# A change to a kernel

A Trainium2 kernel in raw Bass for eight cores. Each change is traced through the code before it is run; then its result is given, and at the end why.

## The inputs

From the reference program:

~~~python
D_MODEL = 1024
BATCH = 2
SEQ = 8192
DEPTH = 2
EPS = 1e-6
NEG_INF = -1e30
CHUNK = 128
A_GROUPS = 4
A_WIDTH = D_MODEL
A_GROUP_DIM = A_WIDTH // A_GROUPS
B_WIDTH = D_MODEL
POOL_WINDOWS = (2, 4, 8, 16)
B_GROUPS = len(POOL_WINDOWS)
B_GROUP_DIM = B_WIDTH // B_GROUPS
MIX0_IN = 3 * A_WIDTH + 2 * B_WIDTH
MIX0_OUT = A_WIDTH + B_WIDTH
N_HEADS = 16
N_KV_HEADS = 4
HEAD_DIM = 64
GQA_GROUP = N_HEADS // N_KV_HEADS
C_WIDTH = N_HEADS * HEAD_DIM
KV_WIDTH = N_KV_HEADS * HEAD_DIM
MIX1_IN = 2 * C_WIDTH + 2 * KV_WIDTH
WINDOW = 128
ATTN_BLOCK = 128
ROPE_THETA = 500000.0
ROT_DIM = HEAD_DIM // 4
kernel_name = "hybrid_gmlp_pool_swa_encoder"
def setup_inputs(seed: int = 0) -> dict:
    key = jax.random.key(seed)
    ks = jax.random.split(key, 16)
    f32 = jnp.float32
    nrm = lambda k, shp, sc: jax.random.normal(k, shp, f32) * sc
    return {
        "x": nrm(ks[0], (BATCH, SEQ, D_MODEL), 1.0),
        "norm_0": 1.0 + nrm(ks[1], (D_MODEL,), 0.05),
        "w_in_0": nrm(ks[2], (D_MODEL, MIX0_IN), D_MODEL ** -0.5),
        "a_v_norm_0": 1.0 + nrm(ks[3], (A_WIDTH,), 0.05),
        "a_spatial_w_0": nrm(ks[4], (A_GROUPS, CHUNK, CHUNK), CHUNK ** -0.5),
        "a_spatial_b_0": 1.0 + nrm(ks[5], (A_GROUPS, CHUNK), 0.1),
        "b_group_w_0": nrm(ks[6], (B_GROUPS, B_GROUP_DIM, B_GROUP_DIM), B_GROUP_DIM ** -0.5),
        "b_scale_0": 1.0 + nrm(ks[7], (B_WIDTH,), 0.05),
        "w_out_0": nrm(ks[8], (MIX0_OUT, D_MODEL), MIX0_OUT ** -0.5),
        "norm_1": 1.0 + nrm(ks[9], (D_MODEL,), 0.05),
        "w_in_1": nrm(ks[10], (D_MODEL, MIX1_IN), D_MODEL ** -0.5),
        "sink_1": nrm(ks[11], (N_HEADS,), 0.5),
        "w_out_1": nrm(ks[12], (C_WIDTH, D_MODEL), C_WIDTH ** -0.5),
        "final_norm": 1.0 + nrm(ks[13], (D_MODEL,), 0.05),
    }
~~~

## The kernel

This version passes the check below. Parts that the changes do not touch are left out, as marked.

~~~python
import collections
import itertools
import numpy as np
import concourse.bass as bass
import concourse.mybir as mybir
from concourse.bass_utils import run_bass_kernel_spmd
from concourse.alu_op_type import AluOpType as ALU
AF = mybir.ActivationFunctionType
F32 = mybir.dt.float32
BF16 = mybir.dt.bfloat16
SBUF_LO = 16512
SBUF_HI = 229344
D = 1024
# ... lines 14 to 20 left out
KB = (6, 7, 4, 5, 2, 3, 0, 1)
# ... lines 22 to 27 left out
    def wait_ge(self, sem, v):
        if self.seen.get(id(sem), 0) < v:
            self.seen[id(sem)] = v
            self.e.wait_ge(sem, v)
class Groups:
    def __init__(self):
# ... lines 34 to 37 left out
        self.bank = {}
        self.before = {}
        self.holder = {}
    def add(self, banks, *name):
        self.n += 1
        self.of[name] = self.n
        self.kinds[name[0]] += 1
        self.nth[name] = self.kinds[name[0]]
        self.bank[name] = banks[0]
        self.before[name] = sorted({self.holder[b] for b in banks if b in self.holder}, key=lambda k: self.of[k])
        for b in banks:
            self.holder[b] = name
    def __getitem__(self, name):
        return self.of[name]
def numbers():
    G = Groups()
    ring = itertools.count()
    def r8(*name):
        G.add([next(ring) % 8], *name)
    def r2(*name):
        G.add([4 + next(ring) % 2], *name)
# ... lines 59 to 105 left out
    for t in range(4):
        r8('kv', t)
    r8('m', 4)
    for t in range(4, 14):
        r8('kv', t)
# ... lines 111 to 120 left out
    G.add([6], 'kr', 3)
    G.add([7], 'kr', 4)
    for i in range(1, 17):
        P, odd = (i - 1) // 2, (i - 1) % 2
        nxt, prev = P + 1 < 8, P > 0
        G.add([0, 1, 2, 3], 'sc', i, 1)
        if i > 14:
            r2('gt', i, i - 15)
        elif not odd and nxt:
            r2('rq', P + 1, 0)
        if i > 1:
            G.add([6, 7], 'av', i - 1, 0)
        if odd and i < 16:
            r2('gt', i, 0)
            r2('gt', i, 1)
# ... lines 136 to 148 stand in the diff
            r2('fn', P - 2)
        if i > 1:
            G.add([6, 7], 'av', i - 1, 1)
        if odd and prev:
# ... lines 153 to 162 stand in the diff
            r2('kv', 16)
            r2('kv', 17)
        elif i == 15:
            r2('gt', 16, 0)
        elif not odd:
            r2('gt', i, 0)
# ... lines 169 to 181 stand in the diff
    def din(name, shape):
        return nc.dram_tensor(name, list(shape), F32, kind="ExternalInput").ap()
    d_xt = din("xt", [128, 8 * NTOK])
    d_xh = din("xh", [128, 8, 16])
    d_wv = din("w_v", [128, 2, 8, 512])
    d_uga = din("w_uga", [8, 128, 2, 8, 128])
    d_bxT = din("w_bxT", [128, 4, 2, 1024])
    d_wg = din("w_g", [128, 4, 2, 256])
    d_gb = din("w_gb", [8, 128, 8, 128])
    d_wo = din("w_o", [8, 128, 16, 128])
    d_wst = din("wsT", [128, 4, 128])
    d_bbc = din("b_bc", [128, 4, 128])
    d_cols = din("cols", [128, 5, 8])
    d_edge = din("edge", [128, 4, 2, 8])
    d_wk = din("w_k", [128, 2, 8, 128])
    d_wvv = din("w_vv", [128, 8, 256])
    d_wq = din("w_q", [128, 2, 4, 8, 128])
    d_wgt = din("w_gt", [128, 2, 8, 512])
    d_wo1 = din("w_o1", [128, 8, 8, 128])
# ... lines 201 to 206 stand in the diff
        n0, w = CH[c]
        return d_xt[:, 8 * n0:8 * (n0 + w)].rearrange("p (k n) -> p k n", k=8)
    def at(name, shape, dtype, off):
        size = int(np.prod(shape[1:])) * (4 if dtype == F32 else 2)
        assert SBUF_LO + off + size <= SBUF_HI, (name, SBUF_LO + off + size - SBUF_HI)
        return nc.alloc_sbuf_tensor_at(name, list(shape), dtype, offset=SBUF_LO + off)
    HT = at("HT", [128, 8, NTOK], BF16, 0)
    HTH = at("HTH", [128, 8, 16], BF16, 36864)
# ... lines 215 to 220 left out
    BSW = at("BSW", [128, 8], F32, C0 + 192)
# ... lines 222 to 264 left out
    L = 37120
# ... lines 266 to 270 left out
    QR = [at(f"QR{i}", [128, 4, 256], BF16, L + 43328 + 4096 * i) for i in range(2)]
    QN = [at(f"QN{i}", [128, 4, 256], BF16, L + 45376 + 4096 * i) for i in range(2)]
    SG = [at(f"SG{i}", [128, D], BF16, L + 51520 + 2048 * i) for i in range(3)]
    Y1 = [at(f"Y1{i}", [128, D], BF16, L + 57664 + 2048 * i) for i in range(2)]
    ON = [at(f"ON{i}", [128, 512], F32, L + 61760 + 2048 * i) for i in range(2)]
    TT = [at(f"TT{i}", [128, 512], F32, L + 65856 + 2048 * i) for i in range(2)]
    RW = [at("RW0", [128, 512], F32, L + 69952), at("RW1", [128, 512], F32, Z + 26752)]
    XR = [at(f"XR{i}", [128, 8, 256], F32, (Z, Z + 8192, P1)[i]) for i in range(3)]
# ... lines 279 to 292 stand in the diff
    w_g = sem("w_g")
    w_gb = [sem(f"w_gb{i}") for i in range(4)]
    w_o = [sem(f"w_o{i}") for i in range(8)]
    xo_in = [sem(f"xo_in{i}") for i in range(2)]
    x1_kept = [sem(f"x1_kept{c}") for c in range(5)]
    w_k, w_vv = sem("w_k"), sem("w_vv")
    w_q = [sem(f"w_q{i}") for i in range(2)]
# ... lines 300 to 306 left out
    pe_grp = sem("pe_grp")
    ones_set, eps_set, mhalf_set, gvh_done, bsw_done, esk_exp, esk_done, vv_ones = (
        sem(n) for n in ("ones_set", "eps_set", "mhalf_set", "gvh_done", "bsw_done", "esk_exp", "esk_done", "vv_ones"))
# ... lines 310 to 314 left out
        sem(n) for n in ("u_gelu", "g_tanh", "g_done", "m_done", "mu_done", "ya_done"))
    wx_act, wx_dve = sem("wx_act"), sem("wx_dve")
    bx_lo, bx_done, pool_sum, p_done, sgf_done, yb_done = (
        sem(n) for n in ("bx_lo", "bx_done", "pool_sum", "p_done", "sgf_done", "yb_done"))
    x1_done, sqf_done, acc_done, rs1_done, h1_done = (
        sem(n) for n in ("x1_done", "sqf_done", "acc_done", "rs1_done", "h1_done"))
# ... lines 321 to 324 left out
    den_done, rd_done, on_done, y_done = sem("den_done"), sem("rd_done"), sem("on_done"), sem("y_done")
    ln_first, y_last = sem("ln_first"), sem("y_last")
    yt_last = [sem(f"yt_last{h}") for h in range(2)]
    xt_done, sqt_done, rst_done, oft_done, t_ln = (
        sem(n) for n in ("xt_done", "sqt_done", "rst_done", "oft_done", "t_ln"))
    x2_done, sq2_done, acc2_done, rs2_done, of_done = (
        sem(n) for n in ("x2_done", "sq2_done", "acc2_done", "rs2_done", "of_done"))
# ... lines 332 to 338 stand in the diff
        if name in ROT:
            return rmul_done, ROT[name]
        return frees[name[0]], N.nth[name]
    def bank(*name):
        return PS[:, N.bank[name], :]
    ROT = {('kr', 0): 1, ('kr', 1): 2, ('rq', 0, 0): 3, ('rq', 0, 1): 4, ('kr', 2): 5, ('kr', 3): 6, ('kr', 4): 7}
    for P in range(1, 8):
# ... lines 346 to 353 left out
    def sp_program(sp):
        def x_part(q, i, k0, k1):
            n0, w, c, a = PARTS[q]
            d = d_xt[:, 8 * CH[c][0]:8 * (CH[c][0] + CH[c][1])].rearrange("p (k n) -> p k n", k=8)
            sp.e.dma_start(out=XC[c % 2][:, k0:k1, a:a + w], in_=d[:, k0:k1, a:a + w]).then_inc(x_in[q][i], 16)
        for i in range(4):
            x_part(0, i, 2 * i, 2 * i + 2)
        sp.e.dma_start(out=COLS[:], in_=d_cols[:, :, :]).then_inc(c_cols, 16)
        sp.wait_ge(w_v[1], 16)
# ... lines 363 to 365 left out
        sp.e.dma_start(out=XH[:], in_=d_xh[:, :, :]).then_inc(c_xh, 16)
        sp.e.dma_start(out=BBC[:], in_=d_bbc[:, :, :]).then_inc(c_bbc, 16)
        sp.e.dma_start(out=EDGE[:], in_=d_edge[:, :, :, :]).then_inc(c_edge, 16)
        sp.e.dma_start(out=ESK[:], in_=d_sink[:, :]).then_inc(c_sink, 16)
        for q in (3, 4, 5):
            sp.wait_ge(h_done, (8, 24, 32)[q - 3])
            for i in range(2):
                x_part(q, i, 4 * i, 4 * i + 4)
        def x_again(c):
            w = CH[c][1]
            sp.e.dma_start(out=XO[c % 2][:, :, 0:w], in_=chunk_in(c)).then_inc(xo_in[c % 2], 16)
        sp.wait_ge(pe_grp, N['x', 7, 5])
        x_again(1)
        sp.wait_ge(p_done, 16)
        x_again(0)
        def rot_chunk(c):
            n0, w = CH[c]
            sp.e.dma_start(out=TK[c][:, :, :], in_=d_rot[:, :, n0:n0 + w]).then_inc(tk_in[c], 16)
        for c in range(5):
            n0, w = CH[c]
            a, b = max(n0, 128), min(n0 + w, 2176)
            if c == 4:
                sp.wait_ge(pe_grp, N['o', 4, 7])
                for k in range(5):
                    rot_chunk(k)
            sp.wait_ge(x1_done, 8 * (c + 1))
            sp.e.dma_start(out=xs[:, :, a:b], in_=XO[c % 2][:, :, a - n0:b - n0]).then_inc(x1_kept[c], 16)
            if c + 2 < 5:
                sp.wait_ge(x1_kept[c], 16)
                sp.wait_ge(h1_done, 8 * (c + 1))
                x_again(c + 2)
        def rot_pair(P):
            n0 = 128 + 256 * P
            sp.e.dma_start(out=TB[P % 2][:, :, :], in_=d_rot[:, :, n0:n0 + 256]).then_inc(tb_in[P % 2], 16)
        def x1_pair(P):
            n0 = 128 + 256 * P
            for c in range(5):
                if CH[c][0] < n0 + 256:
                    sp.wait_ge(x1_kept[c], 16)
            sp.e.dma_start(out=XR[xr(P)][:, :, :], in_=xs[:, :, n0:n0 + 256]).then_inc(xr_in[xr(P)], 16)
        def y_across(i):
            P, a = (i - 1) // 2, (i - 1) % 2
            sp.wait_ge(y_done, 2 * i)
            if P > 1:
# ... lines 410 to 422 stand in the diff
            sp.e.dma_start(out=out[7, :, 4 * half:4 * half + 4, a * 128:(a + 1) * 128],
                           in_=XR[2][:, 4 * half:4 * half + 4, a * 128:(a + 1) * 128]).then_inc(out_done[1], 16)
        def store(P):
            sp.wait_ge(of_done, 8 * (P + 1))
            sp.e.dma_start(out=out[P], in_=XR[P % 2][:, :, :]).then_inc(out_done[P % 2], 16)
        rot_pair(0)
        rot_pair(1)
        sp.wait_ge(h1_done, 40)
        sp.wait_ge(x1_kept[4], 16)
        x1_pair(0)
        x1_pair(1)
        for i in range(2, 17):
            P, odd = (i - 1) // 2, (i - 1) % 2
            if (not odd or P == 0) and P + 2 < 8:
                sp.wait_ge(rot_done, ROT['rq', P, 1])
                rot_pair(P + 2)
            if i == 15:
                sp.wait_ge(pe_grp, N['nq', 7, 1])
                x1_pair(7)
            if odd and 1 < P < 7:
                store(P - 2)
            y_across(i - 1)
# ... lines 445 to 452 stand in the diff
            for half in range(2):
                store_tile(i, half)
        sp.wait_ge(out_done[0], 64)
        sp.wait_ge(out_done[1], 48 + 64)
    def pool_program(pool):
        pool.e.memset(ONES[:], 1.0 / D).then_inc(ones_set, 1)
        pool.e.memset(EPSC[:], EPS).then_inc(eps_set, 1)
# ... lines 460 to 467 left out
        pool.e.dma_start(out=WST[:], in_=d_wst[:, :, :]).then_inc(c_wst, 16)
# ... lines 469 to 472 left out
        for t in range(18):
# ... lines 474 to 479 left out
            pool.e.tensor_scalar(out=st, in0=st, scalar1=EPS, scalar2=None, op0=ALU.add).then_inc(v_mean, 1)
# ... lines 481 to 504 left out
        pool.e.dma_start(out=MK[:], in_=d_mk[:, :, :, :]).then_inc(c_mk, 16)
# ... lines 506 to 520 left out
        for c in range(5):
# ... lines 522 to 525 left out
            pool.e.tensor_tensor(out=a, in0=SQF[0][:, 0:w], in1=SQF[1][:, 0:w], op=ALU.add).then_inc(acc_done, 1)
            for f in range(2, 7):
                pool.wait_ge(sqf_done, 8 * c + f + 1)
                pool.wait_ge(acc_done, 7 * c + f - 1)
                pool.e.tensor_tensor(out=a, in0=a, in1=SQF[f % 2][:, 0:w], op=ALU.add).then_inc(acc_done, 1)
# ... lines 531 to 538 left out
            pool.e.tensor_tensor(out=ACCB[c % 2][:, 0:w], in0=a, in1=SQF[1][:, 0:w], op=ALU.add).then_inc(acc_done, 1)
# ... lines 540 to 550 left out
        def k_rotate(c):
# ... lines 552 to 559 left out
            pool.e.tensor_tensor(out=KR[:, n0:n0 + w], in0=ra, in1=rw, op=ALU.add).then_inc(rot_done, 1)
# ... lines 561 to 567 left out
        def q_add(P, h):
# ... lines 569 to 571 left out
            if P > 1:
                pool.wait_ge(pe_grp, N['sc', 2 * P - 2, 2])
            pool.e.tensor_tensor(out=QR[P % 2][:, 2 * h:2 * h + 2, :].rearrange("p h n -> p (h n)"),
                                 in0=RA[n % 2][:], in1=RW[n % 2][:], op=ALU.add).then_inc(rot_done, 1)
        def y_part(i, h):
# ... lines 577 to 581 left out
            pool.e.tensor_tensor(out=Y1[i % 2][:, h * 512:(h + 1) * 512], in0=ON[h][:],
                                 in1=SG[i % 3][:, h * 512:(h + 1) * 512], op=ALU.mult).then_inc(y_done, 1)
        def squares_01(P):
# ... lines 585 to 587 left out
            pool.e.tensor_tensor(out=ACC[:], in0=SQF[0][:], in1=SQF[1][:], op=ALU.add).then_inc(acc2_done, 1)
        def squares_of(P, k):
            pool.wait_ge(sq2_done, 4 * P + k + 1)
            pool.wait_ge(acc2_done, 4 * P + k - 1)
            pool.e.tensor_tensor(out=ACC[:], in0=ACC[:], in1=SQF[k % 2][:], op=ALU.add).then_inc(acc2_done, 1)
        def squares_end(P):
            pool.wait_ge(acc2_done, 4 * P + 3)
            pool.wait_ge(pe_grp, N['fn', P - 2] if P > 1 else N['m', 3 + P])
            pool.e.tensor_tensor(out=ACCB[P % 2][:, 0:256], in0=ACC[:, 0:256], in1=ACC[:, 256:512],
                                 op=ALU.add).then_inc(acc2_done, 1)
# ... lines 598 to 607 left out
        for i in range(1, 17):
            P, odd = (i - 1) // 2, (i - 1) % 2
            if odd:
# ... lines 611 to 619 left out
            else:
                if P + 1 < 8:
                    q_sin(P + 1, 0)
                if i > 1:
                    y_part(i - 1, 0)
                if P + 1 < 8:
                    q_add(P + 1, 0)
                    q_sin(P + 1, 1)
                if i > 1:
# ... lines 629 to 634 stand in the diff
            for i in range(2):
                act.wait_ge(x_in[q][i if q == 0 else 0], 16)
                if q > 1:
                    act.wait_ge(pe_grp, N['n', q - 2])
                act.e.activation(out=SQ[q % 2][:, 2 * i:2 * i + 2, 0:w], in_=XC[c % 2][:, 2 * i:2 * i + 2, a:a + w],
                                 func=AF.Square).then_inc(sq_act, 1)
        def rstd(r, p, n, ln_done, done):
            act.wait_ge(eps_set, 1)
# ... lines 643 to 645 left out
        def norm_x(q):
# ... lines 647 to 650 left out
            rstd(RS[q % 2][:, 0:w], bank('n', q)[:, 0:w], q + 1, n_ln, rs_done)
        def v_part(t, nb):
            act.wait_ge(pe_grp, N['v', t, nb])
            act.e.activation(out=VB[:, t, nb * 512:(nb + 1) * 512], in_=bank('v', t, nb),
# ... lines 655 to 687 left out
        for b in range(8):
            if b == 7:
                for fb in range(8):
                    act.wait_ge(pe_grp, N['f', fb, 0])
                    act.e.activation(out=WX[:, fb, 0:512], in_=bank('f', fb, 0), func=AF.Identity).then_inc(wx_act, 1)
            for c in range(5):
# ... lines 694 to 698 left out
                act.e.activation(out=UC[n % 2][:, 0:w], in_=bank('u', b, c)[:, 0:w],
# ... lines 700 to 703 left out
                act.e.activation(out=TG[n % 2][:, 0:w], in_=bank('g', b, c)[:, 0:w], func=AF.Tanh,
                                 scale=0.5).then_inc(g_tanh, 1)
        def rows(k):
# ... lines 707 to 712 left out
            sc = BSW[:, KB[k]:KB[k] + 1]
            for c in range(5):
                n0, w = CH[c]
                act.wait_ge(pe_grp, N['x', k, c])
                act.e.activation(out=r[:, 8 + n0:8 + n0 + w], in_=bank('x', k, c)[:, 0:w], func=AF.Identity,
                                 scale=sc).then_inc(bx_done, 1)
            act.wait_ge(pe_grp, N['x', k, 5])
            act.e.activation(out=r[:, 0:8], in_=bank('x', k, 5)[:, 0:8], func=AF.Identity, scale=sc).then_inc(bx_lo, 1)
            act.e.activation(out=r[:, NTOK + 8:NTOK + 16], in_=bank('x', k, 5)[:, 8:16], func=AF.Identity,
                             scale=sc).then_inc(bx_done, 1)
        def gates(k):
            for c in range(5):
# ... lines 725 to 729 left out
                act.e.activation(out=SGF[n % 3][:, 0:w], in_=bank('y', k, c)[:, 0:w], func=AF.Silu).then_inc(
# ... lines 731 to 738 left out
        def norm_1(c):
# ... lines 740 to 744 left out
            rstd(RS[c % 2][:, 0:w], bank('m', c)[:, 0:w], c + 1, m_ln, rs1_done)
# ... lines 746 to 757 left out
        def value(t):
            act.wait_ge(pe_grp, N['kv', t])
            act.e.activation(out=VV[:, t, :, 0:64], in_=bank('kv', t)[:, 0:256].rearrange("p (g d) -> p g d", g=4),
                             func=AF.Identity).then_inc(vv_done, 1)
        def key(c):
            n0, w = CH[c]
            act.wait_ge(pe_grp, N['kn', c])
            act.e.activation(out=KN[:, n0:n0 + w], in_=bank('kn', c)[:, 0:w], func=AF.Identity).then_inc(kn_done, 1)
        def query(P, h):
            act.wait_ge(pe_grp, N['nq', P, h])
            if P > 1:
                act.wait_ge(pe_grp, N['sc', 2 * P - 2, 2])
            act.e.activation(out=QN[P % 2][:, 2 * h:2 * h + 2, :].rearrange("p h n -> p (h n)"),
                             in_=bank('nq', P, h), func=AF.Identity).then_inc(nq_done, 1)
        def exps(i, j):
            act.wait_ge(pe_grp, N['sc', i, j])
            if i > 2:
                act.wait_ge(pe_grp, N['av', i - 2, 1])
            act.e.activation(out=PR[i % 2][:, j, :, :].rearrange("p h q -> p (h q)"),
                             in_=PS[:, 0:4, :].rearrange("p b n -> p (b n)"), func=AF.Exp,
                             scale=0.125).then_inc(exp_done, 1)
        def gate(i, nb):
            n = 2 * (i - 1) + nb
            act.wait_ge(pe_grp, N['gt', i, nb])
            if n > 1:
                act.wait_ge(sg_done, n - 1)
            act.e.activation(out=TT[nb][:], in_=bank('gt', i, nb), func=AF.Tanh, scale=0.5).then_inc(gt_tanh, 1)
        def square(P, k):
            s = 4 * P + k
            act.wait_ge(x2_done, s + 1)
            if s > 1:
                act.wait_ge(acc2_done, 4 * P + 1 if k > 1 else 4 * (P - 1) + 2 + k)
            else:
                act.wait_ge(acc_done, 35)
            act.e.activation(out=SQF[k % 2][:].rearrange("p (h n) -> p h n", h=2),
                             in_=XR[P % 2][:, 2 * k:2 * k + 2, :], func=AF.Square).then_inc(sq2_done, 1)
        def norm_2(P):
            act.wait_ge(pe_grp, N['fn', P])
            act.wait_ge(h1_done, 40)
            if P > 1:
                act.wait_ge(of_done, 8 * (P - 1))
            rstd(RS[P % 2][:, 0:256], bank('fn', P)[:, 0:256], P + 1, f_ln, rs2_done)
# ... lines 800 to 807 left out
        act.wait_ge(c_sink, 16)
# ... lines 809 to 811 left out
        for i in range(1, 17):
            P, odd = (i - 1) // 2, (i - 1) % 2
            if i < 3:
                act.wait_ge(rot_done, ROT['kr', 1] if i == 1 else ROT['kr', 4])
            exps(i, 1)
            if odd:
                if i < 16:
# ... lines 819 to 833 stand in the diff
                else:
                    value(16)
                    value(17)
            elif i == 15:
                gate(15, 0)
                exps(15, 0)
                gate(15, 1)
                exps(15, 2)
                gate(16, 0)
            else:
                exps(i, 0)
# ... lines 845 to 849 left out
                if P > 1:
                    norm_2(P - 2)
                if i > 1:
                    query(P + 1, 1)
                exps(i, 2)
                gate(i, 0)
                gate(i, 1)
        def square_tile(i, half):
            a = (i - 1) % 2
            act.wait_ge(xt_done, 2 * a + half + 1)
            act.e.activation(out=SQT[a][:, 4 * half:4 * half + 4, :],
                             in_=XR[2][:, 4 * half:4 * half + 4, a * 128:(a + 1) * 128],
                             func=AF.Square).then_inc(sqt_done, 1)
        def norm_tile(i):
            a = (i - 1) % 2
# ... lines 865 to 873 stand in the diff
        norm_tile(16)
    def dve_program(dve):
        def squares(q):
            n0, w, c, a = PARTS[q]
            for i in range(2):
                dve.wait_ge(x_in[q][2 + i if q == 0 else 1], 16)
                if q > 1:
# ... lines 881 to 884 left out
        def front(q):
# ... lines 886 to 888 left out
            dve.wait_ge(c_cols, 16)
# ... lines 890 to 894 left out
        def v_norm(t):
            dve.wait_ge(v_rstd, t + 1)
            dve.wait_ge(c_wst, 16)
# ... lines 898 to 906 left out
        dve.wait_ge(c_bbc, 16)
# ... lines 908 to 923 left out
        dve.wait_ge(c_xh, 16)
# ... lines 925 to 940 left out
        for b in range(8):
            if b == 7:
                for fb in range(8):
                    dve.wait_ge(pe_grp, N['f', fb, 1])
                    dve.e.tensor_copy(out=WX[:, fb, 512:1024], in_=bank('f', fb, 1)).then_inc(wx_dve, 1)
            for c in range(5):
# ... lines 947 to 950 left out
                dve.e.scalar_tensor_tensor(out=tg, in0=tg, scalar=1.0, in1=bank('g', b, c)[:, 0:w], op0=ALU.add,
# ... lines 952 to 955 left out
                dve.e.scalar_tensor_tensor(out=m1[:, 0:w].rearrange("p (t i) -> p t i", i=128),
                                           in0=bank('s', b, c)[:, 0:w].rearrange("p (t i) -> p t i", i=128),
                                           scalar=GVH[:, b:b + 1],
                                           in1=BBC[:, b // 2:b // 2 + 1, :].broadcast_to([128, w // 128, 128]),
                                           op0=ALU.mult, op1=ALU.add).then_inc(m_done, 1)
# ... lines 961 to 966 left out
        dve.wait_ge(c_edge, 16)
        for k in range(8):
# ... lines 969 to 971 left out
            for half in range(2):
# ... lines 973 to 981 left out
                while step < w:
# ... lines 983 to 986 left out
                    dve.e.tensor_tensor(out=s[:, 0:size_s], in0=src[:, 0:size_s], in1=src[:, step:step + size_s],
                                        op=ALU.add).then_inc(pool_sum, 1)
# ... lines 989 to 996 left out
                dve.e.scalar_tensor_tensor(out=YB[:, KB[k], t0:t0 + size], in0=r[:, t0 + 8:t0 + 8 + size],
                                           scalar=-float(w), in1=src[:, 0:size], op0=ALU.mult,
                                           op1=ALU.add).then_inc(p_done, 1)
# ... lines 1000 to 1008 left out
        for c in range(5):
            w = CH[c][1]
            for f in range(8):
# ... lines 1012 to 1014 left out
                dve.e.tensor_tensor(out=x, in0=bank('o', c, f)[:, 0:w], in1=x, op=ALU.add).then_inc(x1_done, 1)
# ... lines 1016 to 1018 left out
        def rotate_k(c):
            w = CH[c][1]
            n = ROT['kr', c]
            p = bank('kr', c)[:, 0:w]
            dve.wait_ge(pe_grp, N['kr', c])
            dve.wait_ge(rot_done, n - 2)
            dve.e.stream_shuffle(out=RW[n % 2][:, 0:w], in_=p, mask=SWAP).then_inc(rsw_done, 1)
            dve.wait_ge(tk_in[c], 16)
            dve.e.tensor_tensor(out=RA[n % 2][:, 0:w], in0=p, in1=TK[c][:, 0, :], op=ALU.mult).then_inc(rmul_done, 1)
        def rotate_q(P, h):
            n = ROT['rq', P, h]
            p = bank('rq', P, h)
            dve.wait_ge(pe_grp, N['rq', P, h])
            dve.wait_ge(rot_done, n - 2)
            dve.e.stream_shuffle(out=RW[n % 2][:], in_=p, mask=SWAP).then_inc(rsw_done, 1)
# ... lines 1034 to 1038 left out
        def o_bank(i, h):
            b = N.bank['av', i, h]
            return PS[:, b:b + 2, 0:260].rearrange("p g (h d) -> p g h d", d=65)
        def outputs(i, h):
# ... lines 1043 to 1046 left out
            dve.e.tensor_tensor(out=DEN[h][:].rearrange("p (g h) -> p g h", g=2), in0=o_bank(i, h)[:, :, :, 64],
                                in1=ESK[:, 8 * h:8 * h + 8].rearrange("p (g h) -> p g h", g=2),
                                op=ALU.add).then_inc(den_done, 1)
# ... lines 1050 to 1053 left out
            dve.wait_ge(y_done, n - 2)
# ... lines 1055 to 1057 left out
        def mask(i, j):
            kind = 1 if i == 1 else (2 if i == 16 else 0)
            p = PR[i % 2][:, j, :, :]
            dve.wait_ge(exp_done, N.nth['sc', i, j])
            dve.wait_ge(c_mk, 16)
            dve.e.tensor_tensor(out=p, in0=p, in1=MK[:, kind, j // 2:j // 2 + 1, :].broadcast_to([128, 16, 128]),
                                op=ALU.mult).then_inc(mask_done, 1)
        def gate(i, nb):
            dve.wait_ge(gt_tanh, 2 * (i - 1) + nb + 1)
            if i > 3:
                dve.wait_ge(y_done, 2 * (i - 3))
            dve.e.scalar_tensor_tensor(out=SG[i % 3][:, nb * 512:(nb + 1) * 512], in0=TT[nb][:], scalar=1.0,
                                       in1=bank('gt', i, nb), op0=ALU.add, op1=ALU.mult).then_inc(sg_done, 1)
        def add_x1(P, k):
            x = XR[P % 2][:, 2 * k:2 * k + 2, :]
            dve.wait_ge(pe_grp, N['oo', P, k])
            dve.wait_ge(xr_in[P % 2], 16 * (P // 2 + 1))
            dve.e.tensor_tensor(out=x, in0=bank('oo', P, k).rearrange("p (h n) -> p h n", h=2), in1=x,
                                op=ALU.add).then_inc(x2_done, 1)
        def norm_2(P):
            dve.wait_ge(rs2_done, P + 1)
            dve.wait_ge(x2_done, 4 * P + 4)
# ... lines 1080 to 1092 left out
        for i in range(1, 17):
            P, odd = (i - 1) // 2, (i - 1) % 2
            if odd:
                if i < 16:
                    outputs(i - 1, 0)
                    gate(i, 0)
                    if P > 1:
                        final(P - 2, 1, 4)
                    gate(i, 1)
                    if P > 1:
                        final(P - 2, 4, 8)
# ... lines 1104 to 1123 stand in the diff
                gate(15, 1)
                outputs(14, 1)
                mask(15, 0)
                gate(16, 0)
                mask(15, 2)
            else:
                rotate_q(P + 1, 0)
                if i > 1:
# ... lines 1132 to 1135 left out
                mask(i, 0)
                if P > 1:
                    norm_2(P - 2)
                    final(P - 2, 0, 1)
                mask(i, 2)
                gate(i, 0)
                gate(i, 1)
        def add_tile(i, half):
            a = (i - 1) % 2
            x = XR[2][:, 4 * half:4 * half + 4, a * 128:(a + 1) * 128]
            dve.wait_ge(pe_grp, N['ot', i, half])
            dve.wait_ge(xr_in[2], 16)
            dve.e.tensor_tensor(out=x, in0=bank('ot', i, half).rearrange("p (f n) -> p f n", f=4), in1=x,
                                op=ALU.add).then_inc(xt_done, 1)
        def final_tile(i):
            a = (i - 1) % 2
            dve.wait_ge(rst_done, a + 1)
            dve.wait_ge(xt_done, 2 * a + 2)
            for f in range(8):
                x = XR[2][:, f, a * 128:(a + 1) * 128]
                dve.e.scalar_tensor_tensor(out=x, in0=x, scalar=COLS[:, 2, f:f + 1],
                                           in1=RS[1][:, a * 256:a * 256 + 128], op0=ALU.mult,
                                           op1=ALU.mult).then_inc(oft_done, 1)
        outputs(16, 0)
        outputs(16, 1)
        dve.wait_ge(on_done, 32)
# ... lines 1162 to 1175 stand in the diff
            for was in N.before[name]:
                s, v = freed(was)
                pe.wait_ge(s, v)
            return PS[:, N.bank[name], :]
        def sums(q):
            p = take('n', q)
            pe.wait_ge(ones_set, 1)
            w = 16 if q == 6 else PARTS[q][1]
            for i, kc in enumerate((0, 1, 2, 3, 4, 5, 6, 7) if q < 3 else (0, 4, 1, 5, 2, 6, 3, 7)):
                if q == 6:
                    pe.wait_ge(sq_dve, 13)
                    sq = SQH[:, kc, :]
                else:
                    if kc < 4:
                        pe.wait_ge(sq_act, 2 * q + kc // 2 + 1)
                    else:
                        pe.wait_ge(sq_dve, 2 * q + kc // 2 - 1)
                    sq = SQ[q % 2][:, kc, 0:w]
                m = pe.e.matmul(p[:, 0:w], ONES[:], sq, start=i == 0, stop=i == 7)
            m.then_inc(pe_grp, 1)
        def v_part(t, nb):
            q = t // 2 if t < 6 else chunk_of(t) + 1
            p = take('v', t, nb)
            for kc in range(8):
                pe.wait_ge(h_done, 8 * q + kc + 1)
                pe.wait_ge(w_v[4 * nb + kc // 2], 16)
                m = pe.e.matmul(p, HT[:, kc, t * 128:(t + 1) * 128], WV[:, nb, kc, :], start=kc == 0, stop=kc == 7)
# ... lines 1203 to 1223 left out
        def features(p, w, c):
            n0, size = CH[c]
            for kc in range(8):
                m = pe.e.matmul(p[:, 0:size], w(kc), HT[:, kc, n0:n0 + size], start=kc == 0, stop=kc == 7)
            m.then_inc(pe_grp, 1)
        for b in range(8):
            if b == 7:
                for fb in range(8):
                    for half in range(2):
                        p = take('f', fb, half)
# ... lines 1234 to 1243 left out
            for c in range(5):
                features(take('u', b, c), lambda kc: w[:, 0, kc, :], c)
                features(take('g', b, c), lambda kc: w[:, 1, kc, :], c)
                p = take('s', b, c)
# ... lines 1248 to 1253 left out
        def rows(k):
# ... lines 1255 to 1257 left out
            for c in range(5):
                features(take('x', k, c), lambda kc: WX[:, kc, e0:e0 + 128], c)
            p = take('x', k, 5)
            pe.wait_ge(h_done, 56)
            for kc in range(8):
                m = pe.e.matmul(p[:, 0:16], WX[:, kc, e0:e0 + 128], HTH[:, kc, :], start=kc == 0, stop=kc == 7)
            m.then_inc(pe_grp, 1)
        def gates(k):
            pe.wait_ge(w_gb[k % 4], 16 * (k // 4 + 1))
            for c in range(5):
                features(take('y', k, c), lambda kc: GB[k % 4][:, kc, :], c)
# ... lines 1269 to 1275 left out
        def norm_1(c):
            w = CH[c][1]
            p = take('m', c)
            pe.wait_ge(acc_done, 7 * c + 7)
            pe.e.matmul(p[:, 0:w], ONES[:], ACCB[c % 2][:, 0:w], start=True, stop=True).then_inc(pe_grp, 1)
        for c in range(5):
            n0, w = CH[c]
            for f in range(8):
                p = take('o', c, f)
                pe.wait_ge(w_o[f], 16)
                pe.wait_ge(ya_done, 40)
                for kc in range(8):
                    pe.e.matmul(p[:, 0:w], WO[:, f, kc, :], YA[:, kc, n0:n0 + w], start=kc == 0, stop=False)
# ... lines 1289 to 1295 left out
        def value(t):
            p = take('kv', t)
            pe.wait_ge(w_vv, 16)
            pe.wait_ge(h1_done, 8 * chunk_of(t) + 8)
            for kc in range(8):
                m = pe.e.matmul(p[:, 0:256], HT[:, kc, t * 128:(t + 1) * 128], WVV[:, kc, :], start=kc == 0,
                                stop=kc == 7)
            m.then_inc(pe_grp, 1)
        def key(kind, c):
            p = take(kind, c)
            pe.wait_ge(w_k, 16)
            pe.wait_ge(h1_done, 8 * c + 8)
            features(p, lambda kc: WK[:, 0 if kind == 'kr' else 1, kc, :], c)
# ... lines 1309 to 1311 left out
        def query(kind, P, h):
            n0 = 128 + 256 * P
            r = 0 if kind == 'rq' else 1
            p = take(kind, P, h)
            pe.wait_ge(w_q[r], 16)
            for x in range(2):
                for kc in range(8):
                    m = pe.e.matmul(p[:, x * 256:(x + 1) * 256], WQ[:, r, 2 * h + x, kc, :], HT[:, kc, n0:n0 + 256],
                                    start=kc == 0, stop=kc == 7)
            m.then_inc(pe_grp, 1)
        def gate(i, nb):
            p = take('gt', i, nb)
            pe.wait_ge(w_gt[nb], 16)
            for kc in range(8):
                m = pe.e.matmul(p, HT[:, kc, i * 128:(i + 1) * 128], WGT[:, nb, kc, :], start=kc == 0, stop=kc == 7)
            m.then_inc(pe_grp, 1)
        def outs(P, k):
            p = take('oo', P, k)
            pe.wait_ge(yt_in[0], 16 * (P + 1))
            pe.wait_ge(yt_in[1], 16 * (P + 1))
            pe.wait_ge(w_o1[k // 2], 16)
            for x in range(2):
                for kc in range(8):
                    m = pe.e.matmul(p[:, x * 256:(x + 1) * 256], WO1[:, 2 * k + x, kc, :], YT[P % 2][:, kc, :],
                                    start=kc == 0, stop=kc == 7)
            m.then_inc(pe_grp, 1)
        def outs_tile(i, half):
            a = (i - 1) % 2
            p = take('ot', i, half)
            pe.wait_ge(w_o1[half], 16)
            for x in range(4):
                for kc in range(8):
# ... lines 1344 to 1350 stand in the diff
        def norm_tile(i):
            a = (i - 1) % 2
            p = take('ft', i)
            for f in range(8):
                pe.wait_ge(sqt_done, 2 * a + f // 4 + 1)
                m = pe.e.matmul(p[:, 0:128], ONES[:], SQT[a][:, f, :], start=f == 0, stop=f == 7)
            m.then_inc(pe_grp, 1)
        def norm_2(P):
            p = take('fn', P)
            pe.wait_ge(acc2_done, 4 * P + 4)
            pe.e.matmul(p[:, 0:256], ONES[:], ACCB[P % 2][:, 0:256], start=True, stop=True).then_inc(pe_grp, 1)
        def scores(i, j):
            P, a = (i - 1) // 2, (i - 1) % 2
            k0, q0 = (i - 1 + j) * 128, a * 128
            take('sc', i, j)
            pe.wait_ge(rot_done, max(ROT['rq', P, 1], ROT['kr', chunk_of(i - 1 + j)]))
            pe.wait_ge(nq_done, 2 * P + 2)
            pe.wait_ge(kn_done, chunk_of(i - 1 + j) + 1)
            for kt, qt, first in ((KR, QR, True), (KN, QN, False)):
                for g in range(4):
                    r = slice(32 * g, 32 * g + 32)
                    m = pe.e.matmul(PS[:, g, :].rearrange("p (h q) -> p h q", h=4), kt[r, k0:k0 + 128],
                                    qt[P % 2][r, :, q0:q0 + 128], start=first, stop=not first)
            m.then_inc(pe_grp, 1)
        def values(i, h):
            take('av', i, h)
            b = N.bank['av', i, h]
# ... lines 1378 to 1401 left out
        for i in range(1, 17):
            P, odd = (i - 1) // 2, (i - 1) % 2
            nxt, prev = P + 1 < 8, P > 0
            scores(i, 1)
            if i > 14:
                gate(i, i - 15)
            elif not odd and nxt:
                query('rq', P + 1, 0)
            if i > 1:
                values(i - 1, 0)
            if odd and i < 16:
                gate(i, 0)
                gate(i, 1)
# ... lines 1415 to 1420 stand in the diff
                query('nq', P + 1, 0)
            elif i == 1:
                value(14)
                value(15)
            elif i == 15:
                gate(15, 1)
            if not odd and 1 < P < 7:
                norm_2(P - 2)
            if i > 1:
                values(i - 1, 1)
            if odd and prev:
# ... lines 1432 to 1441 stand in the diff
                value(16)
                value(17)
            elif i == 15:
                gate(16, 0)
# ... lines 1446 to 1458 stand in the diff
        @block.tensor
        def _(e):
            pe_program(Lane(e))
        @block.scalar
        def _(e):
            act_program(Lane(e))
        @block.vector
# ... lines 1466 to 1474 left out
def _prep(inputs):
    f = lambda a: np.ascontiguousarray(np.asarray(a, dtype=np.float32))
# ... lines 1477 to 1487 left out
    common = {
        "w_v": halves(w0[:, 1024:2048]),
        "w_uga": f(np.stack([blocks(w0[:, 0:1024]), blocks(w0[:, 2048:3072])], axis=2)),
# ... lines 1491 to 1493 left out
        "w_o": blocks(f(inputs["w_out_0"])),
        "wsT": f(f(inputs["a_spatial_w_0"]).transpose(2, 0, 1)),
        "b_bc": f(np.broadcast_to(f(inputs["a_spatial_b_0"])[None, :, :], (128, 4, 128))),
        "cols": f(np.stack([col(inputs[n]) for n in ("norm_0", "norm_1", "final_norm", "a_v_norm_0", "b_scale_0")],
                           axis=1)),
        "w_k": f(blocks(k).transpose(1, 0, 2, 3)),
        "w_vv": f(kcp(w1[:, 1280:1536])),
# ... lines 1501 to 1506 stand in the diff
    qq = np.arange(128)[None, :]
    maskP = (kk >= qq).astype(np.float32)
    maskN = (kk <= qq).astype(np.float32)
    inv = (500000.0 ** (-np.arange(0, 16, 2, dtype=np.float32) / 16.0)).astype(np.float32)
    maps = []
    for c in range(N_CORES):
        b, q = c // 4, c % 4
        start = q * 2048 - 128
        xpad = np.zeros((NTOK + 16, D), np.float32)
# ... lines 1516 to 1518 left out
        xt = np.concatenate([xT[:, :, 8 + n0:8 + n0 + w].reshape(128, -1) for n0, w in CH], axis=1)
        xh = np.concatenate([xT[:, :, 0:8], xT[:, :, NTOK + 8:]], axis=2)
        masks = np.zeros((128, 3, 2, 128), np.float32)
# ... lines 1522 to 1524 left out
        edge = np.ones((128, 4, 2, 8), np.float32)
        for g, w in enumerate(WIN):
            t = np.arange(8)
            if q == 0:
                edge[:, g, 0, :] = w / (t + w // 2 - np.maximum(t - w // 2, 0))
            if q == 3:
                t = S_LEN - 8 + t
                edge[:, g, 1, :] = w / (np.minimum(t + w // 2, S_LEN) - (t - w // 2))
        pos = (start + np.arange(NTOK)).astype(np.float32)
        ang = pos[None, :] * inv[:, None]
        cos, sin = np.cos(ang).astype(np.float32), np.sin(ang).astype(np.float32)
        rot = np.zeros((4, 32, 2, NTOK), np.float32)
# ... lines 1537 to 1544 left out
def kernel(**inputs):
# ... lines 1546 to 1550 left out
    outp = np.empty((2, S_LEN, D), np.float32)
    for c in range(N_CORES):
        b, q = c // 4, c % 4
        outp[b, q * 2048:(q + 1) * 2048] = np.asarray(res.results[c]["out"]).transpose(0, 3, 2, 1).reshape(2048, D)
    return outp
~~~

## The check

Each version is built for the chip and then run in the instruction-level simulator with its race detector on. The run must end, and the outputs must be finite and agree with the reference within bounds. A version can fail by a data race, a semaphore race, a deadlock, NaN or inf, wrong values, a read of memory that it has not written, or a refusal by the build. The simulator fills memory that was never written with NaN and refuses most reads of bytes that still belong to an earlier tile.

## Change 1, to the kernel above

~~~diff
--- before.py
+++ after.py
@@ -136,13 +136,15 @@
         elif nxt:
             r2('rq', P + 1, 1)
         G.add([0, 1, 2, 3], 'sc', i, 0)
+        if i == 16:
+            r2('fn', 5)
         if odd and prev:
             r2('oo', P - 1, 0)
         elif odd or (P > 0 and nxt):
             r2('nq', P + 1, 0)
         elif i == 1:
-            r2('kv', 14)
-            r2('kv', 15)
+            G.add([6], 'kv', 14)
+            G.add([7], 'kv', 15)
         elif i == 15:
             r2('gt', 15, 1)
         if not odd and 1 < P < 7:
@@ -153,10 +155,10 @@
             r2('oo', P - 1, 1)
         elif odd or (P > 0 and nxt):
             r2('nq', P + 1, 1)
+        G.add([0, 1, 2, 3], 'sc', i, 2)
         if i == 16:
-            r2('fn', 5)
-        G.add([0, 1, 2, 3], 'sc', i, 2)
-        if odd and prev:
+            r2('oo', 6, 2)
+        elif odd and prev:
             r2('oo', P - 1, 2)
             r2('oo', P - 1, 3)
         elif i == 2:
@@ -169,13 +171,16 @@
             r2('gt', i, 1)
     G.add([6, 7], 'av', 16, 0)
     G.add([0, 1], 'av', 16, 1)
+    r2('oo', 6, 3)
     r2('ot', 15, 0)
+    G.add([2], 'yt', 0)
     r2('ot', 15, 1)
+    G.add([3], 'yt', 1)
     r2('fn', 6)
-    G.add([2], 'ft', 15)
     r2('ot', 16, 0)
+    G.add([6], 'ft', 15)
     r2('ot', 16, 1)
-    G.add([3], 'ft', 16)
+    G.add([7], 'ft', 16)
     return G
 def build():
     nc = bass.Bass("TRN2", target_bir_lowering=False)
@@ -201,6 +206,7 @@
     d_mk = din("masks", [128, 3, 2, 128])
     d_rot = din("rot", [128, 2, NTOK])
     d_sink = din("sink_bc", [128, 16])
+    d_id = din("ident", [128, 128])
     xs = nc.dram_tensor("x1_kept", [128, 8, NTOK], F32).ap()
     out = nc.dram_tensor("out", [8, 128, 8, 256], F32, kind="ExternalOutput").ap()
     def chunk_in(c):
@@ -279,14 +285,15 @@
     RA = [at("RA0", [128, 512], F32, Z + 16384), at("RA1", [128, 512], F32, P1 + 32768)]
     YT = [at(f"YT{i}", [128, 8, 256], BF16, Z + 29824 + 4096 * i) for i in range(2)]
     TB = [at(f"TB{i}", [128, 2, 256], F32, Z + 38016 + 2048 * i) for i in range(2)]
+    IDN = at("IDN", [128, 128], BF16, 4608)
     SQT = [at(f"SQT{i}", [128, 8, 128], BF16, 2048 * i) for i in range(2)]
     PS = nc.alloc_psum_tensor("ps", [128, 8, 512], F32)
     N = numbers()
     def sem(name):
         return nc.alloc_semaphore(name=name)
     x_in = [[sem(f"x_in{c}_{i}") for i in range(4 if c == 0 else 2)] for c in range(6)]
-    c_xh, c_cols, c_bbc, c_edge, c_wst, c_mk, c_sink = (
-        sem(n) for n in ("c_xh", "c_cols", "c_bbc", "c_edge", "c_wst", "c_mk", "c_sink"))
+    c_xh, c_cols, c_bbc, c_edge, c_wst, c_mk, c_sink, c_id = (
+        sem(n) for n in ("c_xh", "c_cols", "c_bbc", "c_edge", "c_wst", "c_mk", "c_sink", "c_id"))
     w_v = [sem(f"w_v{i}") for i in range(8)]
     w_uga = [sem(f"w_uga{i}") for i in range(4)]
     w_bxT = [sem(f"w_bxT{i}") for i in range(2)]
@@ -332,7 +339,7 @@
     frees = {'n': n_ln, 'v': v_gelu, 'u': u_gelu, 'g': g_done, 's': m_done, 'x': bx_done, 'y': sgf_done,
              'o': x1_done, 'm': m_ln, 'kv': vv_done, 'kn': kn_done,
              'nq': nq_done, 'gt': sg_done, 'oo': x2_done, 'fn': f_ln, 'sc': exp_done, 'av': on_done,
-             'ot': xt_done, 'ft': t_ln}
+             'ot': xt_done, 'ft': t_ln, 'yt': y_done}
     def freed(name):
         if name[0] == 'f':
             return (wx_dve if name[2] else wx_act), name[1] + 1
@@ -410,13 +417,6 @@
                 sp.wait_ge(pe_grp, N['oo', P - 2, 3])
             sp.e.dma_start_transpose(out=YT[P % 2][:, :, a * 128:(a + 1) * 128], in_=Y1[i % 2][:, :]).then_inc(
                 yt_in[a], 16)
-        def last_across(h):
-            if h:
-                sp.wait_ge(y_last, 1)
-            else:
-                sp.wait_ge(y_done, 31)
-            sp.e.dma_start_transpose(out=YT[1][:, 4 * h:4 * h + 4, 128:256],
-                                     in_=Y1[0][:, 512 * h:512 * h + 512]).then_inc(yt_last[h], 16)
         def store_tile(i, half):
             a = (i - 1) % 2
             sp.wait_ge(oft_done, 8 * a + 4 * half + 4)
@@ -445,8 +445,6 @@
             if odd and 1 < P < 7:
                 sp.wait_ge(out_done[P % 2], 16 * (P // 2))
                 x1_pair(P)
-        last_across(0)
-        last_across(1)
         store(5)
         store(6)
         for i in (15, 16):
@@ -629,6 +627,9 @@
                     y_part(i - 1, 1)
                 if P + 1 < 8:
                     q_add(P + 1, 1)
+                if i == 15:
+                    pool.wait_ge(pe_grp, N['gt', 1, 1])
+                    pool.e.dma_start(out=IDN[:], in_=d_id[:, :]).then_inc(c_id, 16)
     def act_program(act):
         def squares(q):
             n0, w, c, a = PARTS[q]
@@ -819,15 +820,18 @@
                     gate(i, 0)
                 gate(i, 1)
                 exps(i, 0)
+                if i == 16:
+                    norm_2(5)
                 if P == 0:
                     query(1, 0)
                     query(1, 1)
                 else:
                     square(P - 1, 0)
-                    square(P - 1, 1)
+                    if i < 16:
+                        square(P - 1, 1)
+                exps(i, 2)
                 if i == 16:
-                    norm_2(5)
-                exps(i, 2)
+                    square(6, 1)
                 if P > 0:
                     square(P - 1, 2)
                     square(P - 1, 3)
@@ -865,9 +869,14 @@
             act.wait_ge(pe_grp, N['ft', i])
             act.wait_ge(of_done, 48)
             rstd(RS[1][:, a * 256:a * 256 + 128], bank('ft', i)[:, 0:128], a + 1, t_ln, rst_done)
+        def yt_copy():
+            act.wait_ge(pe_grp, N['yt', 0])
+            act.e.activation(out=YT[1][:, 0:4, 128:256], in_=bank('yt', 0).rearrange("p (f n) -> p f n", f=4),
+                             func=AF.Identity).then_inc(yt_last[0], 1)
+        square_tile(15, 0)
+        yt_copy()
+        square_tile(15, 1)
         norm_2(6)
-        square_tile(15, 0)
-        square_tile(15, 1)
         norm_tile(15)
         square_tile(16, 0)
         square_tile(16, 1)
@@ -1104,20 +1113,24 @@
                 else:
                     gate(16, 1)
                     outputs(15, 0)
+                    mask(16, 0)
                 if P > 0:
                     add_x1(P - 1, 0)
                 outputs(i - 1, 1)
                 if P > 0:
                     add_x1(P - 1, 1)
-                mask(i, 0)
-                if i == 16:
+                if i < 16:
+                    mask(i, 0)
+                    if P > 0:
+                        add_x1(P - 1, 2)
+                    mask(i, 2)
+                    if P > 0:
+                        add_x1(P - 1, 3)
+                else:
                     norm_2(5)
                     final(5, 0, 4)
-                if P > 0:
-                    add_x1(P - 1, 2)
-                mask(i, 2)
-                if P > 0:
-                    add_x1(P - 1, 3)
+                    mask(16, 2)
+                    add_x1(6, 2)
             elif i == 15:
                 gate(15, 0)
                 outputs(14, 0)
@@ -1162,14 +1175,18 @@
         dve.wait_ge(yt_in[1], 112)
         dve.e.tensor_tensor(out=Y1[0][:, 512:1024], in0=ON[1][:], in1=SG[16 % 3][:, 512:1024],
                             op=ALU.mult).then_inc(y_last, 1)
+        add_x1(6, 3)
+        add_tile(15, 0)
+        dve.wait_ge(pe_grp, N['yt', 1])
+        dve.e.tensor_copy(out=YT[1][:, 4:8, 128:256],
+                          in_=bank('yt', 1).rearrange("p (f n) -> p f n", f=4)).then_inc(yt_last[1], 1)
+        add_tile(15, 1)
         final(5, 4, 8)
-        add_tile(15, 0)
-        add_tile(15, 1)
         norm_2(6)
         final(6, 0, 8)
-        final_tile(15)
         add_tile(16, 0)
         add_tile(16, 1)
+        final_tile(15)
         final_tile(16)
     def pe_program(pe):
         def take(*name):
@@ -1344,7 +1361,7 @@
                     if i == 15:
                         pe.wait_ge(yt_in[0], 128)
                     else:
-                        pe.wait_ge(yt_last[kc // 4], 16)
+                        pe.wait_ge(yt_last[kc // 4], 1)
                     m = pe.e.matmul(p[:, x * 128:(x + 1) * 128], WO1[:, 4 * half + x, kc, :],
                                     YT[1][:, kc, a * 128:(a + 1) * 128], start=kc == 0, stop=kc == 7)
             m.then_inc(pe_grp, 1)
@@ -1415,6 +1432,8 @@
             elif nxt:
                 query('rq', P + 1, 1)
             scores(i, 0)
+            if i == 16:
+                norm_2(5)
             if odd and prev:
                 outs(P - 1, 0)
             elif odd or (P > 0 and nxt):
@@ -1432,10 +1451,10 @@
                 outs(P - 1, 1)
             elif odd or (P > 0 and nxt):
                 query('nq', P + 1, 1)
+            scores(i, 2)
             if i == 16:
-                norm_2(5)
-            scores(i, 2)
-            if odd and prev:
+                outs(6, 2)
+            elif odd and prev:
                 outs(P - 1, 2)
                 outs(P - 1, 3)
             elif i == 2:
@@ -1446,13 +1465,28 @@
             elif not odd:
                 gate(i, 0)
                 gate(i, 1)
+        def turn(h):
+            p = take('yt', h)
+            pe.wait_ge(c_id, 16)
+            if h:
+                pe.wait_ge(y_last, 1)
+            else:
+                pe.wait_ge(y_done, 31)
+            for k in range(4):
+                f = 4 * h + k
+                m = pe.e.matmul(p[:, k * 128:(k + 1) * 128], Y1[0][:, f * 128:(f + 1) * 128], IDN[:], start=True,
+                                stop=True)
+            m.then_inc(pe_grp, 1)
         values(16, 0)
         values(16, 1)
+        outs(6, 3)
         outs_tile(15, 0)
+        turn(0)
         outs_tile(15, 1)
+        turn(1)
         norm_2(6)
+        outs_tile(16, 0)
         norm_tile(15)
-        outs_tile(16, 0)
         outs_tile(16, 1)
         norm_tile(16)
     with nc.Block() as block:
@@ -1501,6 +1535,7 @@
         "w_q": f(blocks(q).reshape(2, 4, 128, 8, 128).transpose(2, 0, 1, 3, 4)),
         "w_gt": halves(w1[:, 1536:2560]),
         "w_o1": f(blocks(f(inputs["w_out_1"])).transpose(1, 0, 2, 3)),
+        "ident": np.eye(128, dtype=np.float32),
         "sink_bc": f(np.broadcast_to(f(inputs["sink_1"])[None, :], (128, 16))),
     }
     kk = np.arange(128)[:, None]
~~~

### Trace

1. Hunks in order.
 - `numbers`: 'fn' 5 moves to right after 'sc' 16,0. 'kv' 14 and 15 move from the 4/5 ring to banks 6 and 7. 'oo' 6,2 stays after 'sc' 16,2, and 'oo' 6,3 goes after 'av' 16,1. New 'yt' 0 and 1 go in banks 2 and 3; 'ft' 15 and 16 go to banks 6 and 7.
 - `d_id`, `IDN` at byte 4608 and `c_id` are new; `frees` gains 'yt'.
 - SP loses `last_across`. Pool gains the load of `IDN` at i == 15.
 - ACT: `norm_2(5)` is earlier, `square(6,1)` comes after `exps(16,2)`, `yt_copy` is new, and the tail is reordered.
 - DVE: `mask(16,0)` is earlier, `add_x1(6,3)` is in the tail, there is a new copy of 'yt' 1, and the tail is reordered.
 - PE: the order follows `numbers`, `turn` is new, and the `yt_last` wait drops from 16 to 1.
 - `_prep` adds `ident`.

2. Does PE issue match the numbering, on which every `pe_grp` wait depends? At i=16 PE issues sc1, gt 16,1, av 15,0, sc0, fn 5, oo 6,0, av 15,1, oo 6,1, sc2, oo 6,2. The tail is av 16,0, av 16,1, oo 6,3, ot 15,0, yt 0, ot 15,1, yt 1, fn 6, ot 16,0, ft 15, ot 16,1, ft 16. `numbers` lists the same names in the same order. `turn` increments once per group through its last `m`. The numbering agrees.

3. 'kv' 14 and 15 at i=1. The holders of banks 6 and 7 are 'kr' 3 and 'kr' 4, so PE waits for `rmul_done` 6 and 7. Could that block DVE? DVE's loop opens at i=1 with `rotate_q(P + 1, 0)`, whose ROT number follows 7, so the k rotations precede it. `rotate_k(4)` waits for 'kr' 4, `rot_done` 5 and `tk_in[4]`, all fed by work before the loop. The next taker, 'av' 1,0 at i=2, waits for `vv_done` of both. Two draws fewer leave the ring's parity unchanged.

4. Ring banks at the end, with X and Y for 4 and 5 in some order: gt 15,0 X; gt 15,1 Y; gt 16,0 X; gt 16,1 Y; fn 5 X; oo 6,0 Y; oo 6,1 X; oo 6,2 Y; oo 6,3 X; ot 15,0 Y; ot 15,1 X; fn 6 Y; ot 16,0 X; ot 16,1 Y. So fn 5 waits for the DVE gate of 16,0 (in i=15), oo 6,1 waits for `f_ln` 6, and fn 6 waits for `xt_done` 1. ot 16,1 waits for `f_ln` 7.

5. Is there a cycle at i=16?
 - PE `norm_2(5)` needs `acc2_done` 24. Pool's squares of pair 5 follow ACT's `square(5,·)` at i=14, and the even branch of Pool's loop holds no squares.
 - ACT runs exps 1, gate(16,1), exps 0, `norm_2(5)`. That needs fn 5 and `of_done` 32, both available.
 - `square(6,0)` needs `add_x1(6,0)`. DVE reaches it after gate(16,1), outputs(15,0) and mask(16,0), which needs only exps 0, earlier on ACT.
 - PE then reaches scores(16,2) without needing square(6,0): av 15,1 needs outputs(15,0), and oo 6,1 needs `f_ln` 6.
 - `exps(16,2)` frees DVE's `mask(16,2)`. DVE's `norm_2(5)` before it needs `rs2_done` 6, already issued by ACT.
 No cycle appears here.

6. `square(6,3)` now needs `add_x1(6,3)`, which stands after outputs(16,0), outputs(16,1) and the `y_last` multiply on DVE. Outputs(16,1) waits for `y_done` of tile 15's half 1. If Pool put `y_part(15,1)` behind `squares_of(6,3)`, this would be a cycle. Pool's odd branch is left out, so its order is not printed. On DVE outputs(15,1) comes before `add_x1(6,1)`, so `y_part(15,1)` is ready before `squares_01(6)` is, but that does not prove the order. `y_part(16,0)` may stand on either side: its `on_done` needs no Pool square of pair 6, and oo 6,3 precedes `turn(0)`. The printed lines show no cycle.

7. Who writes `IDN`, and over what? `HT` starts at 0 with rows of 36864/8 = 4608 bytes, so `IDN` covers bytes 4608 to 4863, which are `HT[:, 1, 0:128]`. `SQT` ends at 4096. Tile 0 is read by value 0 and the keys of chunk 0; gates and queries start at column 128. Pool waits for `N['gt', 1, 1]`, a later PE group, and the Trainium skill's tensor page says matmuls complete in program order. Those readers waited for `h1_done`, so DVE's writes to `HT` are also earlier. At i=15 `odd` is 0, so the else branch does run. The fp32 to bf16 cast is issued from GpSimd, as the DMA page requires. PE waits for `c_id` 16.

8. `turn`: lhsT is `Y1[0][:, f*128:(f+1)*128]` and rhs is the bf16 identity, so out[d, token] = Y1[token, f*128+d], laid out as YT wants. Four matmuls with start share one bank. The PSUM page says start clears bits and not data, and nothing accumulates here, so all four blocks survive. Half 0 waits for `y_done` 31 and half 1 for `y_last`. Banks 2 and 3 were last held by 'sc' 16,2, freed by `exp_done`; 'av' 16,1 uses only 0 and 1. No later group takes 2 or 3, so the odd `'yt': y_done` entry is never consulted.

9. The copies write `YT[1][:, 0:4, 128:256]` on ACT and `[:, 4:8, ...]` on DVE. The old readers, outs(5,·), precede `turn` on PE, and each copy waits for its 'yt' group. `y_across(15)` writes columns 0:128 only. Tile 16's reads wait for `yt_last[kc // 4]` at 1, matching one increment each. Both copies read PSUM fp32 and write SBUF bf16, which those engines may do.

10. Tail cycles?
 - DVE waits for yt 1 before `add_tile(15,1)`. PE reaches yt 1 through ot 15,1, whose bank needs only `add_x1(6,3)`, already done. ACT does `square_tile(15,0)` after `xt_done` 1, then `yt_copy`, and `square_tile(15,1)` after DVE's copy.
 - fn 6 needs `xt_done` 1 and `acc2_done` 28. ACT `norm_2(6)` needs `of_done` 40. `norm_tile(15)` needs `of_done` 48 from `final(5, 4, 8)`, which comes before DVE's `rs2_done` wait, so `RS[1]` is not overwritten early.
 - ft 15 and ft 16 wait for 'av' 16,0's `on_done`. `square_tile(16,·)` needs `add_tile(16,·)`, now ahead of `final_tile(15)`, so DVE is not waiting for ft 15 there.
 - Each `final_tile` waits for its `rst_done`, and the store counts are unchanged.

11. The removed transposes carried the waits for `y_done` 31 and `y_last`; both now stand in `turn`. The WAR wait for `yt_in[1]` 112 before the second half's write of `Y1[0]` remains.

12. No fault is shown. The riskiest new access is the `IDN` write inside `HT`, closed by the `N['gt', 1, 1]` wait. The remaining doubt is Pool's unprinted order in step 6. The forecast is a pass.

Verdict before the run: it passes the check (chance of passing: 85 in 100).

### Result

The version passed the check. It also gave the right result on a Trainium2 chip.

## Why change 1 passed

A near version failed with a data race:

~~~text
RaceCondition: Single-core race (core 0)
WRITE(IDN_146) without proper synchronization with prior op READ(HT_43) which is PE instruction #4939, but this WRITE is only synchronized with PE instructions through #4930. The current op is SDMA packets on SWDGE queue 0 (qPoolDynamic) engines 0,1,2,3,4,5,6,7,8,9,10,11,12,13,14,15 (#45 on engine 0).
Prior Instruction I-5787 :  PE Matmult out=[dt.float32@ps_set+2560:[[4096, 128], [1, 512]]] in=[dt.bfloat16@WGT_110_set:[[8192, 128], [1, 512]], dt.bfloat16@HT_43_set+2048:[[18432, 128], [1, 128]]] start_tensor_calc=True stop_tensor_calc=False tile_size=(128, 128) tile_position=(0, 0) 
[cut]
~~~

From that version to this one:

~~~diff
--- before.py
+++ after.py
@@ -286,5 +286,5 @@
     YT = [at(f"YT{i}", [128, 8, 256], BF16, Z + 29824 + 4096 * i) for i in range(2)]
     TB = [at(f"TB{i}", [128, 2, 256], F32, Z + 38016 + 2048 * i) for i in range(2)]
-    IDN = at("IDN", [128, 128], BF16, 4096)
+    IDN = at("IDN", [128, 128], BF16, 4608)
     SQT = [at(f"SQT{i}", [128, 8, 128], BF16, 2048 * i) for i in range(2)]
     PS = nc.alloc_psum_tensor("ps", [128, 8, 512], F32)
~~~

The change could most easily break at the load of the identity matrix, because `IDN` lies inside `HT`, which PE still reads in the pair loop. Each `HT` row takes 36864/8 = 4608 bytes, or 2304 columns. At offset 4608 the 256 bytes of `IDN` are `HT[:, 1, 0:128]`, tile 0. In the printed second-layer code only `value(0)` and the keys of chunk 0 read that tile. `pool.wait_ge(pe_grp, N['gt', 1, 1])` waits for a later PE group, and the tensor page says matmuls complete in program order.

The near version kept that wait, but put `IDN` at 4096. There its bytes are `HT[:, 0, 2048:2176]`, tile 16. The message names a PE read of `HT_43_set+2048`, 128 columns, with `WGT` as the other operand, starting a group. That matches kc = 0 of `gate(16, 0)`, which PE issues at i = 15, long after group 'gt' 1,1. The message agrees: read #4939 lies past #4930, the last PE instruction the write is ordered with. #4930 is not the end of group 'gt' 1,1: the eight matmuls between the two match `scores(15, 2)`, which puts #4930 at the end of `values(14, 1)`. Pool's earlier steps, probably `y_part(14, 1)` just before the load, carried the order that far, and it still falls short of this read.

The deciding rule, from the code and the message: the wait must cover the last reader of the overlaid bytes. Offset 4608 makes the unchanged wait sufficient.

The trace in hindsight. Step 7 decided it: it turned `IDN`'s offset into `HT[:, 1, 0:128]`, listed the readers of tile 0 and matched them to the 'gt' 1,1 wait. The near version's message confirms that this placement carries the risk. Step 6 rested on Pool's odd branch, whose lines are left out; the completed run settles that its order makes no cycle. Step 3 also leaned on unprinted lines for where the k rotations and the ACT evacuations of 'kv' 14 and 15 stand, and the run settles those too. The pass on the chip agrees with the four-block transposes and the copies of steps 8 and 9.

To carry over. When a new buffer is laid over part of a tensor that is still in use, convert its byte offset into that tensor's indices and check that the wait before the write covers the last reader of exactly those columns.
